# A change to a kernel

A Trainium2 kernel in raw Bass. Each change is traced through the code before it is run; then its result is given, and at the end why.

## The inputs

From the reference program:

~~~python
D_MODEL = 1024
BATCH = 1
SEQ = 256
DEPTH = 2
EPS = 1e-6
HEAD_DIM = 64
ROPE_THETA = 10000.0
BLOCK = 128
SWA_HEADS = 8
SWA_KV_HEADS = 2
SWA_WINDOW = BLOCK
DSA_HEADS = 8
DSA_KV_HEADS = 2
IDX_HEADS = 4
IDX_DIM = 64
DSA_TOPK = 256
RET_HEADS = 4
RET_KEY_DIM = 64
RET_VAL_DIM = 128
RET_CHUNK = 128
POOL_WINDOWS = (2, 4, 8, 16)
POOL_GROUP_DIM = 128
N_BRANCH = 4
BRANCH_WIDTH = 512
MEM_LEN = 256
X_HEADS = 4
X_HEAD_DIM = D_MODEL // X_HEADS
D_FF = (7 * D_MODEL) // 2
N_EXPERTS = 8
TOP_K = 2
IN_SIZES = (
    SWA_HEADS * HEAD_DIM, SWA_KV_HEADS * HEAD_DIM, SWA_KV_HEADS * HEAD_DIM,
    DSA_HEADS * HEAD_DIM, DSA_KV_HEADS * HEAD_DIM, DSA_KV_HEADS * HEAD_DIM,
    IDX_HEADS * IDX_DIM, IDX_DIM, IDX_HEADS,
    RET_HEADS * RET_KEY_DIM, RET_HEADS * RET_KEY_DIM, RET_HEADS * RET_VAL_DIM, RET_HEADS * RET_VAL_DIM,
    len(POOL_WINDOWS) * POOL_GROUP_DIM,
    N_BRANCH * D_MODEL,
)
D_IN = sum(IN_SIZES)
kernel_name = "hybrid_gated_parallel_mixer_block"
def setup_inputs(seed: int = 0) -> dict:
    key = jax.random.key(seed)
    ks = jax.random.split(key, 24)
    f32 = jnp.float32
    n_dense = (DEPTH + 1) // 2
    n_moe = DEPTH // 2
    n_pool = len(POOL_WINDOWS)
    xw = X_HEADS * X_HEAD_DIM
    def dense(k, shape, fan_in):
        return jax.random.normal(k, shape, f32) * (fan_in ** -0.5)
    def gain(k, shape, scale=0.02):
        return 1.0 + scale * jax.random.normal(k, shape, f32)
    return {
        "x": jax.random.normal(ks[0], (BATCH, SEQ, D_MODEL), f32),
        "mem": jax.random.normal(ks[1], (BATCH, MEM_LEN, D_MODEL), f32),
        "positions": jnp.arange(SEQ, dtype=jnp.int32)[None, :]
        + jax.random.randint(ks[2], (BATCH, 1), 0, 1024, dtype=jnp.int32),
        "norm_mix": gain(ks[3], (DEPTH, D_MODEL)),
        "w_in": dense(ks[4], (DEPTH, D_MODEL, D_IN), D_MODEL),
        "attn_sink": 0.5 * jax.random.normal(ks[5], (DEPTH, SWA_HEADS), f32),
        "w_branch": dense(ks[6], (DEPTH, N_BRANCH, BRANCH_WIDTH, D_MODEL), BRANCH_WIDTH),
        "w_out": dense(ks[7], (DEPTH, D_MODEL, D_MODEL), D_MODEL),
        "pool_w": dense(ks[8], (DEPTH, n_pool, POOL_GROUP_DIM, POOL_GROUP_DIM), POOL_GROUP_DIM),
        "pool_scale": gain(ks[9], (DEPTH, n_pool * POOL_GROUP_DIM), 0.1),
        "norm_cross": gain(ks[10], (DEPTH, D_MODEL)),
        "norm_mem": gain(ks[11], (DEPTH, D_MODEL)),
        "w_xq": dense(ks[12], (DEPTH, D_MODEL, xw), D_MODEL),
        "w_xkv": dense(ks[13], (DEPTH, D_MODEL, 2 * xw), D_MODEL),
        "w_xo": dense(ks[14], (DEPTH, xw, D_MODEL), xw),
        "norm_ffn": gain(ks[15], (DEPTH, D_MODEL)),
        "dense_w_gu": dense(ks[16], (n_dense, D_MODEL, 2 * D_FF), D_MODEL),
        "dense_w_down": dense(ks[17], (n_dense, D_FF, D_MODEL), D_FF),
        "router_w": dense(ks[18], (n_moe, D_MODEL, N_EXPERTS), D_MODEL),
        "moe_w_gu": dense(ks[19], (n_moe, N_EXPERTS, D_MODEL, 2 * D_FF), D_MODEL),
        "moe_w_down": dense(ks[20], (n_moe, N_EXPERTS, D_FF, D_MODEL), D_FF),
        "norm_final": gain(ks[21], (D_MODEL,)),
    }
def setup_inputs(seed=0):
    import zlib
    import numpy as np
    out = dict(_drawn_inputs(seed))
    spreads = {}
    factors = {'attn_sink': 4.372, 'norm_cross': 2.667, 'norm_final': 2.747}
    for name, (base, spread) in spreads.items():
        noise = np.random.default_rng([zlib.crc32(name.encode()), seed]).standard_normal(out[name].shape)
        drawn = base * np.exp(spread * noise) if base else spread * noise
        out[name] = __import__('jax').numpy.asarray(drawn.astype(out[name].dtype))
    for name, factor in factors.items():
        out[name] = (out[name] * factor).astype(out[name].dtype)
    return out
~~~

## The kernel

This version passes the check below. Parts that the changes do not touch are left out, as marked.

~~~python
import math
from contextlib import ExitStack
import numpy as np
import concourse.bass as bass
from concourse import mybir
F32 = mybir.dt.float32
F32R = mybir.dt.float32r
I32 = mybir.dt.int32
U32 = mybir.dt.uint32
ALU = mybir.AluOpType
ACT = mybir.ActivationFunctionType
AX = mybir.AxisListType
P = 128
EPS = 1e-6
ROPE_THETA = 10000.0
HEAD_DIM = 64
N_SEL = 64
NEG = -1.0e30
TAKEN = -3.0e38
TWO_PI = 2.0 * math.pi
PI2_A = 6.28125
PI2_B = 4059 / 2.0 ** 21
PI2_C = TWO_PI - PI2_A - PI2_B
TRIG_SINES = 4
TRIG_DECAY = 8
TRIG_REDUCED = 19
ROUTE_FIRST = 3
ROUTE_MEMBER = 10
ROUTE_COUNTED = 15
NO_SLOT = 1000.0
CAP = 96
GROUP = 32
GROUPS_X = CAP // GROUP
STRIPS = P // GROUP
ROUTE_IDS = 6
LIGHT = 4
JOB_ORDER = (0, 4, 1, 5, 2, 6, 3, 7)
SCATTER_AT = (1, 3)
FIRST_KEY = 8192.0
TURNED = [f"x{w}{n}" for w in "kq" for n in range(4)]
SLOTS = 6
CYCLE = 6
LEAD = 5
RING = 40960
RING_LEAD = 512
UNIT = 512
XUNITS = 2
# ... lines 48 to 53 stand in the diff
        self.blocks = ktiles // 4
        self.numbers = [None] * self.blocks
def plan_chunks():
    spec = [("pu", 8, 512), ("idx", 8, 324), ("bq", 8, 512), ("kv", 8, 512), ("aq", 8, 512),
            ("rqk", 8, 512), ("rv", 8, 512), ("rg", 8, 512)]
    for branch in "DCAB":
        for half in range(2):
            spec += [(f"gate{branch}{half}", 8, 512), (f"up{branch}{half}", 4, 512)]
    for names, kt in ((("xk0", "xk1"), 4), (("out0", "out1"), 8), (("xk2", "xk3", "xq0", "xq1", "xq2", "xq3"), 4),
                      (("xkv2", "xkv3", "xo0", "xo1"), 8)):
        spec += [(name, kt, 512) for name in names]
    chunks = [Chunk(name, kt, n, i % 2) for i, (name, kt, n) in enumerate(spec)]
    by_name = {c.name: c for c in chunks}
    order = []
    for c in chunks:
        if c.name in ("pu", "xo0"):
            pair = by_name["idx" if c.name == "pu" else "xo1"]
            order += [(c, 0), (pair, 0), (c, 1), (pair, 1)]
        elif c.name not in ("idx", "xo1"):
            order += [(c, i) for i in range(c.blocks)]
    for n, (c, i) in enumerate(order):
        c.numbers[i] = n
    return chunks, order
def plan_dense(units):
    order = [("g", 0, 0), ("u", 0, 0), ("g", 0, 1), ("u", 0, 1)]
    for u in range(1, units):
        order += [(w, u, i) for w in "gu" for i in range(2)] + [("d", u - 1, i) for i in range(2)]
    return order + [("d", units - 1, i) for i in range(2)]
class Signal:
    def __init__(self, sem, steps):
        self.sem, self.steps = sem, list(steps)
    def at(self, turn, step):
        return turn * len(self.steps) + (self.steps.index(step) + 1)
GROUPS = ["a0", "a1", "b0", "b1"]
def plan_job():
    return [(w, k) for w in "gu" for k in range(8)] + [("d", k) for k in range(sum(XW) // (P * ROWS))]
def block_floats(step):
    return 1024 * ROWS if step[0] == "d" else sum(XW)
def plan_ring(job, jobs, straddle=True):
    pieces, freed_by, before, at = [], [], [], 0
    for j in range(jobs):
        pieces.append([])
        freed_by.append([])
        for o, step in enumerate(job):
            size = block_floats(step)
            if not straddle and at + size > RING:
                at = 0
            here = [(at, min(at + size, RING))] + ([(0, at + size - RING)] if at + size > RING else [])
            at = (at + size) % RING
            pieces[j].append(here)
            freed_by[j].append(max([n for n, there in before if any(a < d and c < b for a, b in there for c, d in here)], default=None))
            before.append(((j, o), here))
    return pieces, freed_by
def plan_spare(job):
    pieces, freed_by = plan_ring(job, 1, straddle=False)
    return pieces[0], [n[1] if n else None for n in freed_by[0]]
def slab(v):
    return XW[v] // STRIPS
def small_uses(layer):
    uses = ["h0", "h1", "h2", "h3"]
    if layer == 0:
        uses += ["gains"]
    uses += ["pool0", "pool1", "pooly0", "pooly1", "tr_idx0", "tr_idx1"]
    if layer == 0:
        uses += ["w0", "w1", "w2", "w3"]
    uses += ["tr_bq0", "tr_bq1", "lg0a", "lg0b", "tr_kv0", "tr_kv1", "lg1a", "lg1b", "tr_aq0", "tr_aq1",
             "tr_rqk0", "tr_rqk1", "s_a0_0", "s_a0_1", "st0", "st1", "st2", "st3",
             "p_a0_0", "p_a0_1", "ro0", "ro1", "o_a0", "s_a1_0", "s_a1_1", "s_a1_2", "s_a1_3",
             "p_a1_0", "p_a1_1", "p_a1_2", "p_a1_3", "tC0", "tC1", "o_a1", "s_b0_0", "s_b0_1",
             "p_b0_0", "p_b0_1", "o_b0", "s_b1_0", "s_b1_1", "s_b1_2", "s_b1_3",
             "p_b1_0", "p_b1_1", "p_b1_2", "p_b1_3", "o_b1",
             "m0", "m1", "m2", "m3", "c0", "c1", "c2", "c3",
             "xs00", "xs10", "xp00", "xp10", "xs01", "xs11", "xt0", "xt1",
             "xp01", "xp11", "xt2", "xt3", "f0", "f1", "f2", "f3"]
    return uses
def build(nc, x_in, mem_in, positions, norm_mix, w_in, attn_sink, w_branch, w_out, pool_w, pool_scale,
          norm_cross, norm_mem, w_xq, w_xkv, w_xo, norm_ffn, dense_w_gu, dense_w_down, router_w,
          moe_w_gu, moe_w_down, norm_final, out):
    DEPTH, D = norm_mix.shape
    T = x_in.shape[1]
# ... lines 134 to 155 left out
    with ctx:
# ... lines 157 to 202 left out
        ones, triu, slots_iota = (pool_m1[:, i, :] for i in range(3))
# ... lines 204 to 210 left out
        iw = sb("iw", [P, NT, 4])
        smx = sb("smx", [P, 8])
        sm = sb("sm", [P, 8])
        snm = sb("snm", [P, 8])
        sds = sb("sds", [P, 8])
        ses = sb("ses", [P, 8])
        ssum = sb("ssum", [P, 8])
        sinv = sb("sinv", [P, 8])
        top8 = sb("top8", [P, 8])
        rss = sb("rss", [P, NT, 4])
        rrt = sb("rrt", [P, NT, 4])
        rrs = sb("rrs", [P, NT, 4])
        def f32_of(ap):
            return ap.bitcast(F32)
        def view(area, lo, *shape):
            n = int(np.prod(shape))
            names = "abcd"[:len(shape)]
            pat = f"p ({' '.join(names)}) -> p {' '.join(names)}"
            return area[:, lo:lo + n].rearrange(pat, **dict(zip(names, shape)))
        scores = view(area_a, 0, 8, T)
        rope1 = view(area_a, 0, NT, 512)
        rope2 = view(area_a, 1024, NT, 512)
        probs_t = view(area_b, 0, 16, P)
        pooled_t = view(area_b, 0, 4, T)
        relu_sb = view(area_b, 1024, 4, T)
        q_tok = view(area_b, 0, NT, D)
        k_tok = view(area_a, 0, NT, D)
        v_tok = o_buf[:, :, :, :].rearrange("p a t n -> p (a t n)").rearrange("p (t n) -> p t n", t=NT)
        decayed = tok[:, :, :].rearrange("p t d -> p (t d)")[:, 0:1536].rearrange("p (h n) -> p h n", h=4)
        xs_scores = view(area_a, 0, NT, 4, T)
        turned_sums = view(area_a, 0, 2, 2, T)
        mem_junk = view(heads_t[:, :, :].rearrange("p a t -> p (a t)"), 0, NT, D)
        kT_hi, qT_hi = view(heads_low, 0, 8, T), view(heads_low, 8 * T, 8, T)
        kT_lo, qT_lo = view(tok_low, 0, 8, T), view(rvg_low, 0, 8, T)
        v_hi = view(o_low, 0, NT, D)
        v_lo = [view(gate_low, 0, NT, 512), view(heads_low, 8 * T, NT, 512)]
        x_probs_hi = view(area_low, 2048, NT, 8, P)
        x_probs_lo = [view(heads_low, 4 * i * T, NT, 4, P) for i in range(2)]
        merged = tok
        hid = view(area_a, 0, NT, 512)
        silu_g = view(area_b, 0, NT, 512)
        flat_heads = heads_t[:, :, :].rearrange("p a t -> p (a t)")
        flat_mem = memT[:, :, :].rearrange("p k n -> p (k n)")
        y_sb = view(flat_heads, 2048, 2, 512)
        pick = view(flat_heads, 3072, NT, CAP)
        turned_pick = view(flat_heads, 3264, 2, T)
        pair_slots = flat_heads[:, 1792:2048]
        by_choice = view(work, 0, 2, NT, 2, JOBS_MAX + 1)
        job_slots = view(flat_heads, 3776, 2, NT, JOBS_MAX + 1)
        quartered = tok[:, :, :].rearrange("p t (b q i) -> p t q b i", b=KD, q=STRIPS)
        rt_area = view(flat_heads, 3840, 512)
        gate_pick = view(flat_heads, 3264, NT, 256)
        got = gate[:, :, :].rearrange("p t n -> p (t n)")
        final_gain = got
        group_sum = rt_area[:, 400:408]
        part_logits = work
        rt_diff, rt_exp = rt_area[:, 132:134], rt_area[:, 134:136]
        gained = flat_heads[:, 0:1024]
        rvg_flat = rvg[:, :, :, :].rearrange("p a t n -> p (a t n)")
        x_silu = [flat_heads[:, 0:896], flat_heads[:, 896:1792], rvg_flat[:, 1152:2048]]
        feed_t = [flat_mem[:, k * T:(k + 1) * T] for k in range(6)] + [flat_heads[:, (k + 8) * T:(k + 9) * T] for k in range(2)]
        o_flat = o_buf[:, :, :, :].rearrange("p a t n -> p (a t n)")
        x_t = view(o_flat, 512, GROUPS_X, KD, GROUP)
        turned_rows = view(o_flat, 1280, GROUPS_X, KD, GROUP)
        hidden0_t = view(flat_mem, 0, GROUPS_X, slab(0) // GROUP, GROUP)
        hidden1_t = view(rvg[:, :, :, :].rearrange("p a t n -> p (a t n)"), 0, GROUPS_X, slab(1) // GROUP, GROUP)
        slot_of = sb("slot_of", [P, NT, 8])
        job_row = sb("job_row", [P, JOBS_MAX + 1])
        slot_now = sb("slot_now", [P, 2, NT, 2])
        route_i = sb("route_i", [P, E + ROUTE_IDS + 1], I32)
        N_MORE = E + ROUTE_IDS
        gain_rows = area_b[0:16, 1024:1024 + P]
        more_rows = area_b[0:56, 1152:1152 + P]
        ang = view(area_b, 0, NT, 32)
        turns_f = view(area_b, 64, NT, 32)
        turns_i = area_b[:, 128:192].bitcast(I32).rearrange("p (a b) -> p a b", a=NT)
        red = view(area_b, 192, NT, 32)
        red2 = view(area_b, 256, NT, 32)
        over = view(area_b, 320, NT, 32)
        inv_freq = view(area_b, 384, 32)
        bank = [ctx.enter_context(nc.psum_tensor(f"bank{i}", [P, 512], F32)) for i in range(8)]
        gate_banks, up_banks = (bank[0:2], bank[2:4], bank[4:6]), (bank[6:8], bank[0:2], bank[2:4])
        down_banks, row_banks, pick_bank = bank[4:6], bank[6:8], bank[0]
        first_gather = [bank[4][:, 0:256], bank[5][:, 0:256], bank[6][:, 0:256], bank[7][:, 256:512]]
        logits, earlier_members = bank[7][:, 0:16], bank[7][:, 64:66]
        placed, members_of = bank[7][:, 80:96], bank[7][:, 96:112]
        def acc(c, t):
            return bank[2 * c.parity + t]
        def small(layer, name):
            return bank[4 + small_bank[layer][name]]
        x_landed = [sem(f"x_landed{part}") for part in range(3)]
        gains_landed = sem("gains_landed")
        more_landed = sem("more_landed")
        pos_landed = sem("pos_landed")
        first_landed = sem("first_landed")
        first_hi = sem("first_hi")
        first_lo = sem("first_lo")
        mem_landed = sem("mem_landed")
        inputs_landed = sem("inputs_landed")
        pool_w_landed = sem("pool_w_landed")
        final_landed = sem("final_landed")
        stored = sem("stored")
        raw_landed = [sem(f"raw_landed{i}") for i in range(SLOTS)]
        kv_landed = [sem(f"kv_landed{i}") for i in range(2)]
        up_landed = [sem(f"up_landed{i}") for i in range(2)]
        hi_done = sem("hi_done")
        lo_done = sem("lo_done")
        block_used = sem("block_used")
        expert_landed = [sem(f"expert_landed{i}") for i in range(len(JOB))]
        final_row_landed = [sem(f"final_row_landed{n}") for n in range(ROWS)]
        expert_used = sem("expert_used")
        up_halved = sem("up_halved")
        small_full = Signal(sem("small_full"), [f"{l} {s}" for l in range(DEPTH) for s in SMALL[l]])
        bank_free = [Signal(sem(f"bank_free{b}"), [f"{l} {s}" for l in range(DEPTH) for s in SMALL[l] if small_bank[l][s] == b])
                     for b in range(4)]
        acc_free = [Signal(sem(f"acc_free{q}"), [c.name for c in CHUNKS if c.parity == q and c.name not in ("bq", "aq", "rqk")]) for q in range(2)]
        consts_ready = sem("consts_ready")
        const_step = sem("const_step")
        trig_step = sem("trig_step")
        trig_dve = sem("trig_dve")
        setup_full = sem("setup_full")
        setup_free = sem("setup_free")
        norm_names = ["mix", "cross", "ffn"]
        norm_act = Signal(sem("norm_act"), [f"{n} {s}" for n in norm_names for s in ("sq", "root")])
        norm_dve = Signal(sem("norm_dve"), [f"{n} {s}" for n in norm_names for s in ("sq", "inv")])
        mem_act = Signal(sem("mem_act"), ["sq", "root"])
        mem_dve = Signal(sem("mem_dve"), ["sq", "inv"])
        tokens_act = sem("tokens_act")
        ends_act = Signal(sem("ends_act"), ["sq0", "root0", "sq1", "root1"])
        ends_dve = Signal(sem("ends_dve"), ["gained", "inv0", "inv1"])
        final_rows = sem("final_rows")
        last_rows = sem("last_rows")
        act_hi = Signal(sem("act_hi"), [f"h{i}" for i in range(4)] + ["pooly0", "pooly1", "tC0", "tC1", "tA0", "tA1",
                                        "tB0", "tB1", "mem 0", "mem 2", "mem 4", "mem 6", "m0", "m1", "m2", "m3"]
                        + [f"c{i}" for i in range(4)]
                        + ["xp00", "xp10", "xt0", "xt1", "xp01", "xp11", "xt2", "xt3"] + [f"f{i}" for i in range(4)])
        values_hi = Signal(sem("values_hi"), ["xkv2", "xkv3"])
        mem_split = Signal(sem("mem_split"), ["0", "2", "4", "6"])
        mem_scaled = sem("mem_scaled")
        turned_hi = Signal(sem("turned_hi"), TURNED)
        turned_lo = Signal(sem("turned_lo"), TURNED)
        mem_turned = Signal(sem("mem_turned"), ["w0", "w1", "w2", "w3"])
        ROPE_CHUNKS = ["idx", "bq", "kv", "aq", "rqk"]
        rope_mult = Signal(sem("rope_mult"), [f"{c}{t}" for c in ROPE_CHUNKS for t in range(NT)])
        rope_add = Signal(sem("rope_add"), [f"{c}{t}" for c in ROPE_CHUNKS for t in range(NT)])
        weigh = Signal(sem("weigh"), [f"{t} head{h}" for t in range(NT) for h in range(4)])
        rank = Signal(sem("rank"), [f"{t} {s}" for t in range(NT) for s in
                                    ["causal"] + [f"{w}{i}" for i in range(8) for w in ("top", "take")] + ["left", "mask"]])
        rank_alone = sem("rank_alone")
        wait_alone = sem("wait_alone")
        soft_dve = {g: Signal(sem(f"soft_dve_{g}"), ["max", "sunk", "shift", "sink shift", "total", "inv"]
                              if g[0] == "a" else ["max", "shift", "inv"]) for g in GROUPS}
        soft_normed = sem("soft_normed")
        branch_split = Signal(sem("branch_split"), ["A", "B"])
        soft_act = {g: Signal(sem(f"soft_act_{g}"), ["exp"] + (["sink exp"] if g[0] == "a" else [])) for g in GROUPS}
        ret_act = Signal(sem("ret_act"), ["squares", "root"])
        ret_dve = Signal(sem("ret_dve"), ["inv"])
        up_added = Signal(sem("up_added"), [f"{b}{h}" for b in "CAB" for h in range(2)])
        xsoft_dve = Signal(sem("xsoft_dve"), [f"{s}{i}" for i in range(2) for s in ("max", "shift0", "shift", "inv", "normed")])
        dense_tr = Signal(sem("dense_tr"), ["tr"])
        dense_silu = Signal(sem("dense_silu"), ["silu"])
        dense_hid = Signal(sem("dense_hid"), ["hid"])
        dense_hi = Signal(sem("dense_hi"), ["hi"])
        dense_lo = Signal(sem("dense_lo"), ["lo"])
        dense_acc = Signal(sem("dense_acc"), ["half0", "half1"])
        units = [str(v) for v in range(XUNITS)]
        ffn_silu = Signal(sem("ffn_silu"), [str(g) for g in range(GROUPS_X)])
# ... lines 378 to 380 left out
        first_x_act = sem("first_x_act")
        first_x_dve = sem("first_x_dve")
# ... lines 383 to 398 left out
        route_full = sem("route_full")
# ... lines 400 to 404 left out
        route_dve = sem("route_dve")
# ... lines 406 to 533 left out
        def _(sp):
# ... lines 535 to 585 left out
            def load_x(part, first, last):
                start(x[:, :, first:last], x_in[0, :, first:last].rearrange("(t p) d -> p t d", p=P), x_landed[part])
# ... lines 588 to 633 left out
        def _(gp):
# ... lines 635 to 711 left out
            step(gp.memset(ones, 1.0))
# ... lines 713 to 717 left out
            gp.affine_select(out=triu, in_=ones, compare_op=ALU.is_gt, fill=0.0, base=0,
# ... lines 719 to 734 left out
        def _(act):
# ... lines 736 to 889 left out
            def work(layer, name, i):
# ... lines 891 to 1008 left out
                elif at == ("xo1", 1):
# ... lines 1010 to 1012 left out
                    else:
# ... lines 1014 to 1018 left out
                        act.activation(part_logits[:, :], bank[0][:, 0:T], ACT.Copy).then_inc(groups_copied, 1)
# ... lines 1020 to 1026 left out
            def dense_work(which, u, i):
# ... lines 1028 to 1031 left out
                if which == "g" and i == 1:
# ... lines 1033 to 1037 left out
                    for t in range(NT):
                        ins = act.activation(silu_g[:, t, :], bank[t][:, :], ACT.Silu, scale=rs_ffn[:, t:t + 1])
# ... lines 1040 to 1047 left out
            def hidden_turned(u, first):
                act.wait_ge(dense_tr.sem, dense_tr.at(u, "tr"))
                for t in range(NT):
                    src = bank[first + t][:, :].rearrange("p (k n) -> p k n", k=4)
                    ins = act.activation(hidden_t(0, u)[:, :, t * P:(t + 1) * P], src, ACT.Copy)
                ins.then_inc(dense_hi.sem, 1)
            def expert_silu(j, first):
                act.wait_ge(expert_used, expert_done(j, U0 - 1))
                if not first:
# ... lines 1057 to 1063 left out
            def first_gathered(q):
                act.wait_ge(first_gathered_full, q + 1)
                for i, k in enumerate((2 * q, 2 * q + 1)):
                    got_k = first_gather[q][:, i * CAP:(i + 1) * CAP].rearrange("p (g n) -> p g n", g=GROUPS_X)
                    ins = act.activation(x_t[:, :, k, :], got_k, ACT.Copy, scale=gain_at(1, "ffn", k))
                ins.then_inc(first_x_act, 1)
            def expert_job(j, first, last=False):
                expert_silu(j, first)
# ... lines 1072 to 1148 left out
        def _(dve):
# ... lines 1150 to 1282 left out
            def rank_rounds(layer, t, first, last):
                w = work[:, 0:P * (t + 1)]
                for i in range(first, last):
# ... lines 1286 to 1452 left out
            def work_of(layer, name, i):
# ... lines 1454 to 1584 left out
                elif at == ("xo0", 1):
                    residual(layer, "xo0")
                    if layer:
                        dve.wait_ge(acc_free[CH["xo0"].parity].sem, acc_free[CH["xo0"].parity].at(layer, "xo0"))
                        dve.tensor_reduce(group_sum, ident[:, :].rearrange("p (g e) -> p e g", g=4)[:, 0:8, :], AX.X, ALU.add)
                        dve.memset(bank[0][:, 0:T], 0.0).then_inc(groups_zeroed, 1)
# ... lines 1591 to 1607 left out
            def hidden_split(u, first):
                dve.wait_ge(dense_hi.sem, dense_hi.at(u, "hi"))
                for t in range(NT):
                    cols = slice(t * P, (t + 1) * P)
                    src = bank[first + t][:, :].rearrange("p (k n) -> p k n", k=4)
                    ins = dve.tensor_tensor(hidden_t(1, u)[:, :, cols], src, f32_of(hidden_t(0, u)[:, :, cols]), ALU.subtract)
                ins.then_inc(dense_lo.sem, 1)
            def dense_work(which, u, i):
# ... lines 1616 to 1622 left out
                if which == "u" and i == 1:
# ... lines 1624 to 1627 left out
                    for t in range(NT):
                        ins = dve.scalar_tensor_tensor(out=hid[:, t, :], in0=bank[2 + t][:, :], scalar=rs_ffn[:, t:t + 1],
                                                       in1=silu_g[:, t, :], op0=ALU.mult, op1=ALU.mult)
                    ins.then_inc(dense_hid.sem, 1)
                if which == "d":
# ... lines 1633 to 1638 left out
                    for t in range(NT):
                        xs = x[:, t, i * 512:(i + 1) * 512]
                        ins = dve.tensor_tensor(xs, xs, bank[4 + 2 * i + t][:, :], ALU.add)
                    ins.then_inc(dense_acc.sem, 1)
            def expert_hidden(j, v, first):
                if v == 0:
                    dve.wait_ge(ffn_silu.sem, ffn_silu.at(j, str(GROUPS_X - 1)))
                    dve.wait_ge(up_halved, j + 1)
                    if not first:
# ... lines 1648 to 1669 left out
            def first_gathered(q):
                dve.wait_ge(first_gathered_full, q + 1)
                for i, k in enumerate((2 * q, 2 * q + 1)):
                    got_k = first_gather[q][:, i * CAP:(i + 1) * CAP].rearrange("p (g n) -> p g n", g=GROUPS_X)
                    ins = dve.tensor_scalar(x_t[:, :, k, :], got_k, gain_at(1, "ffn", k), None, ALU.mult)
                ins.then_inc(first_x_dve, 1)
# ... lines 1676 to 1690 left out
            def expert_job(j, first, last=False):
                if not first:
                    scattered(j - 1)
                picks(j)
                expert_hidden(j, 0, first)
                expert_turned(j, 0)
                expert_hidden(j, 1, first)
# ... lines 1698 to 1702 left out
            def last_scattered(t, half):
                dve.wait_ge(last_full, 2 * t + half + 1)
                xs = x[:, t, half * 512:(half + 1) * 512]
                dve.tensor_tensor(xs, xs, bank[2 * t + half][:, :], ALU.add).then_inc(last_added, 1)
            def step(ins):
                link(ins, route_dve)
# ... lines 1709 to 1712 left out
            member, places, junk = of_tokens(96), of_tokens(144), of_tokens(160)
# ... lines 1714 to 1724 left out
            def route():
                made[0] = 0
                scale_of_sums(rs_ffn, norm_dve, norm_act, 1, "ffn ")
                dve.wait_ge(route_full, 1)
# ... lines 1729 to 1734 left out
                dve.wait_ge(route_full, 2)
# ... lines 1736 to 1739 left out
            def route_members():
# ... lines 1741 to 1745 left out
                step(dve.tensor_tensor(member, chosen[:, :, 0, :], chosen[:, :, 1, :], ALU.add))
                assert made[0] == ROUTE_MEMBER, made
# ... lines 1748 to 1752 left out
            def route_slots():
                step(dve.tensor_scalar(places, member, -NO_SLOT, NO_SLOT, ALU.mult, ALU.add))
                dve.wait_ge(route_full, 3)
                step(dve.tensor_tensor(slot_of[:, :, :], places, placed.rearrange("p (t e) -> p t e", t=NT), ALU.add))
                step(dve.tensor_copy(count, members_of[:, 0:8]))
                step(dve.tensor_tensor(slot_of[:, 1, :], slot_of[:, 1, :], count, ALU.add))
                step(dve.tensor_tensor(count, members_of[:, 8:16], count, ALU.add))
# ... lines 1760 to 1837 left out
            dve.tensor_copy(gains[:, 0:16], bank[0][:, 0:16]).then_inc(setup_free, 1)
# ... lines 1839 to 1897 left out
        def _(pe):
# ... lines 1899 to 1904 left out
            def consume(b, stationary, k0, dsts, n, first, last, low=in_place_lo, between=None, signal_rows=False):
# ... lines 1906 to 1908 left out
                for t, dst in enumerate(dsts):
                    if t and between is not None:
                        between()
                    for kt in range(4):
                        if opening and t == 0:
                            opening_piece(kt)
                        ins = product(dst[:, 0:n], stationary, k0 + kt, slice(t * P, (t + 1) * P), b, low(b), kt, n,
                                      first and kt == 0, last and kt == 3)
# ... lines 1917 to 1964 left out
            def outs_of(layer, g):
# ... lines 1966 to 1969 left out
                for k in range(t + 1):
                    for r in range(2):
                        rows = slice(r * 64, r * 64 + 64)
                        first = r * 4 * (t + 1) + k
                        ins = pe.matmul(b[rows, :].rearrange("p (h n) -> p h n", h=4), v_ab[:, k, which, rows],
                                        probs_t[:, first:first + 3 * (t + 1) + 1:t + 1, :], start=(k == 0), stop=(k == t))
# ... lines 1976 to 2192 left out
            def keep_clock(n, into=2):
                for k in range(n):
                    pe.matmul(bank[into][:, :].rearrange("p (k n) -> p k n", k=2), rvg_low[:, 0:P], rvg_low[:, 0:UNIT].rearrange("p (k n) -> p k n", k=2),
                              start=True, stop=True)
            def router_products(half):
# ... lines 2198 to 2203 left out
                for g in range(4):
                    ins = pe.matmul(bank[0][32 * g:32 * g + 8, 0:T], rw[:, 4 * half + g, :], feed_t[4 * half + g],
# ... lines 2206 to 2208 left out
            def router_logits():
# ... lines 2210 to 2213 left out
                ins.then_inc(route_full, 1)
# ... lines 2215 to 2232 left out
                pe.wait_ge(lo_done, number(b) + (1 + SLOTS))
                wh, wl = turned_view(w_hi, b), turned_view(low_in_place, b)
                for k0 in (0, 4):
                    if k0 and c.name == "xk0":
                        pe.wait_ge(mem_split.sem, mem_split.at(layer, "6"))
                    elif k0 and c.name == "xq0":
                        emptied(layer, "c3")
                    for j in range(2):
                        cols = slice(j * P, (j + 1) * P)
                        whole, high = acc(c, j)[:, :].rearrange("p (a n) -> p a n", a=2), acc(c, j)[:, 0:T]
                        steps = [(part, k) for part in ((0, 1) if k0 == 0 else (1, 0)) for k in range(k0, k0 + 4)]
                        for part, k in steps:
                            if part:
                                ins = pe.matmul(high, wl[:, k, cols], moving[:, 0, k, :], start=False, stop=False)
                            else:
                                ins = pe.matmul(whole, wh[:, k, cols], moving[:, 0:2, k, :], start=(k == 0), stop=(k == KD - 1))
                ins.then_inc(block_used, 1)
            def mix_block(layer, c, i):
                ready(layer, c.name, i)
                at = CHUNKS.index(c)
                if at >= 2 and i == 0:
                    released(layer, CHUNKS[at - 2].name)
                stationary, k0 = stationary_of(c.name)
                if c.name in TURNED:
                    turned_products(layer, c, chunk_block(layer, c, i), stationary)
                    after(layer, c.name, i)
                    return
                consume(chunk_block(layer, c, i), stationary, k0 + 4 * i, [acc(c, t) for t in range(NT)], c.n,
                        i == 0, i == c.blocks - 1, between=lambda: within(layer, c.name, i),
                        signal_rows=(layer, c.name, i) == (DEPTH - 1, "xo1", 1))
                after(layer, c.name, i)
            def turn_hidden(u, first):
                pe.wait_ge(dense_hid.sem, dense_hid.at(u, "hid"))
                for t in range(NT):
                    for k in range(4):
                        ins = pe.transpose(bank[first + t][:, k * P:(k + 1) * P], hid[:, t, k * P:(k + 1) * P], ident[:, :])
                ins.then_inc(dense_tr.sem, 1)
            def dense_within(which, u, i):
                if (which, u, i) == ("d", UNITS - 2, 1):
                    turn_hidden(UNITS - 1, 0)
                elif (which, u, i) == ("d", UNITS - 1, 1):
                    mix_rows(0)
            def dense_unit_block(which, u, i):
                b = dense_block(which, u, i)
                if which == "d":
                    if i == 0:
                        pe.wait_ge(dense_lo.sem, dense_lo.at(u, "lo"))
                    if u:
                        pe.wait_ge(dense_acc.sem, dense_acc.at(u - 1, f"half{i}"))
                    consume(b, stat1, 4 * (u % 2), [bank[4 + 2 * i + t] for t in range(NT)], UNIT, True, True,
                            between=lambda: dense_within(which, u, i))
                    return
                if u and i == 0:
                    if which == "g":
                        pe.wait_ge(dense_silu.sem, dense_silu.at(u - 1, "silu"))
                    else:
                        pe.wait_ge(dense_hid.sem, dense_hid.at(u - 1, "hid"))
                if u == 0 and which == "g":
                    emptied(0, "f3" if i else "f1")
                consume(b, stat0, 4 * i, [bank[2 * "gu".index(which) + t] for t in range(NT)], UNIT, i == 0, i == 1)
                if which == "g" and i == 1 and u:
                    if u >= 2:
                        pe.wait_ge(dense_acc.sem, dense_acc.at(u - 2, "half0"))
                    turn_hidden(u - 1, 4)
                if (which, u, i) == ("g", 0, 0):
                    feed_rows(0, 1)
            def up_products(j, o, g, v):
                which, k = JOB[o]
                dst = (gate_banks if which == "g" else up_banks)[g][v]
                b, hi = 4 * v, 4 * v + slab(v) // P
                while b < hi:
                    at = ring_at(j, o, b * UNIT)
                    n = min(hi - b, (RING - at) // UNIT)
                    w = ring[:, at:at + n * UNIT].rearrange("p (b q c) -> p q b c", q=STRIPS, c=GROUP * ROWS)
                    cols = slice((b - 4 * v) * P, (b - 4 * v + n) * P)
                    for q in range(STRIPS):
                        ins = pe.matmul(dst[rows_of(q), cols], x_t[:, g, k, :], w[:, q, :, :], start=(k == 0), stop=(k == KD - 1))
                    b += n
                return ins
            def up_block(j, o, groups, first):
                for g in range(groups):
                    if o == G0 and g == 2:
                        if first:
                            pe.wait_ge(first_x_dve, 1)
                        else:
                            pe.wait_ge(y_copied_act, j)
                            pe.wait_ge(y_copied_dve, j)
                    if o == U0 and g:
                        pe.wait_ge(ffn_silu.sem, ffn_silu.at(j, str(g - 1)))
                    for v in range(XUNITS):
                        ins = up_products(j, o, g, v)
                ins.then_inc(expert_used, 1)
            def up_blocks_by_half(j, groups):
                for v in range(XUNITS):
                    for o in range(D0 - UP_TAIL, D0):
                        if v == 0:
                            pe.wait_ge(expert_landed[o], expert_in(j, o))
                        for g in range(groups):
                            ins = up_products(j, o, g, v)
                        if v:
                            ins.then_inc(expert_used, 1)
                        elif o == D0 - 1:
                            ins.then_inc(up_halved, 1)
            def down_products(j, o, groups):
                v, m0 = (0, (o - D0) * ROWS) if o < D1 else (1, (o - D1) * ROWS)
                hidden = (hidden0_t, hidden1_t)[v]
                opens, ends = o == D0, o == len(JOB) - 1
                for n in range(ROWS):
                    if by_row(j, o):
                        pe.wait_ge(final_row_landed[n], 16)
                    for h in range(2):
                        for a in range(2):
                            at = ring_at(j, o, n * D + h * 512)
                            ins = pe.matmul(down_banks[0][rows_of(2 * h + a), :], hidden[:, a, m0 + n, :], ring[:, at:at + 512],
                                            start=(opens and n == 0), stop=(ends and n == ROWS - 1))
                    if groups < GROUPS_X or n % 2 == 0:
                        continue
                    for a in range(2):
                        for h in range(2):
                            at = ring_at(j, o, (n - 1 + a) * D + h * 512)
                            ins = pe.matmul(down_banks[1][rows_of(2 * h + a), :], hidden[:, 2, m0 + n - 1 + a, :], ring[:, at:at + 512],
                                            start=(opens and n == 1), stop=(ends and n == ROWS - 1))
                ins.then_inc(expert_used, 1)
            def expert_ready(j, o, first):
                if o == G0 and not first:
                    pe.wait_ge(x_scaled, j)
                    pe.wait_ge(pick_copied, j)
                elif first and o < U0 and o % 2 == 0:
                    q = o // 2
                    pe.wait_ge(first_x_dve if q % 2 else first_x_act, q // 2 + 1)
                elif first and o == U0:
                    pe.wait_ge(route_dve, ROUTE_COUNTED)
                elif o == U0:
                    pe.wait_ge(scatter_added, j * (2 * NT))
                elif o == D0:
                    pe.wait_ge(ffn_tr.sem, ffn_tr.at(j, "0"))
                    if not first:
                        pe.wait_ge(y_copied_act, j)
                        pe.wait_ge(y_copied_dve, j)
                elif o == D1:
                    pe.wait_ge(ffn_tr.sem, ffn_tr.at(j, "1"))
                if not by_row(j, o):
                    pe.wait_ge(expert_landed[o], expert_in(j, o))
            def gather(q):
                for i, kt in enumerate((2 * q, 2 * q + 1)):
                    for t in range(NT):
                        ins = pe.matmul(first_gather[q][:, i * CAP:(i + 1) * CAP], tok[:, t, kt * P:(kt + 1) * P],
                                        pick[:, t, :], start=(t == 0), stop=(t == NT - 1))
                ins.then_inc(first_gathered_full, 1)
            def rows_of_next(j, groups):
                pe.wait_ge(picks_made, j + 1)
                pe.wait_ge(ffn_hid.sem, ffn_hid.at(j, "1"))
                for g in range(groups):
                    for t in range(NT):
                        for q in range(STRIPS):
                            ins = pe.matmul(row_banks[g // 2][rows_of(q), g % 2 * 256:g % 2 * 256 + 256], pick[:, t, rows_of(g)],
                                            quartered[:, t, q, :, :], start=(t == 0), stop=(t == NT - 1))
                ins.then_inc(rows_full, 1)
                for b in range(2):
                    for t in range(NT):
                        at = (2 * b + t) * P
                        ins = pe.transpose(pick_bank[:, at:at + P], gate_pick[:, t, b * P:(b + 1) * P], ident[:, :])
                ins.then_inc(pick_turned, 1)
            def scatter(t, banks, full, groups):
                for b in range(groups - 1):
                    for h in range(2):
                        rows = slice(64 * h, 64 * h + 64)
                        ins = pe.matmul(banks[h][:, :], turned_pick[rows, b, t * P:(t + 1) * P], y_sb[rows, b, :],
                                        start=(b == 0), stop=(b == groups - 2))
                        if b == groups - 2:
                            ins.then_inc(full, 1)
            def outputs_ready(j):
                pe.wait_ge(y_copied_act, j + 1)
                pe.wait_ge(y_copied_dve, j + 1)
                pe.wait_ge(pick_copied, j + 1)
            def scatter_last(j, groups):
# ... lines 2409 to 2414 stand in the diff
                        up_blocks_by_half(j, groups)
# ... lines 2416 to 2421 stand in the diff
                        down_products(j, o, groups)
                    if o in SCATTER_AT and not first:
                        t = SCATTER_AT.index(o)
                        if t == 0:
                            outputs_ready(j - 1)
                        else:
                            pe.wait_ge(scatter_added, j * (2 * NT) - 2)
                        scatter(t, row_banks, scatter_full, groups_before)
                    if o == PICKS_AT:
                        rows_of_next(j, groups_next)
            pe.sem_inc(block_used, SLOTS)
            pe.wait_ge(consts_ready, 1)
            pe.wait_ge(gains_landed, 16)
            pe.transpose(bank[0][:, 0:16], gain_rows, ident[0:16, 0:16]).then_inc(setup_full, 1)
            for q in range(2):
                pe.wait_ge(x_landed[q], 16)
                rows_t(0, f"h{q}", x, q)
            pe.wait_ge(setup_free, 1)
            for layer in range(DEPTH):
                for c, i in ORDER:
                    mix_block(layer, c, i)
                if layer == 0:
                    for step in DENSE:
                        dense_unit_block(*step)
            first_member, member = rt_area[:, 0:NT], rt_area[:, 96:112]
            pe.wait_ge(route_dve, ROUTE_FIRST)
            pe.matmul(earlier_members, triu, first_member, start=True, stop=False)
            pe.matmul(earlier_members[:, 1:NT], ones, first_member[:, 0:1], start=False, stop=True).then_inc(route_full, 1)
            keep_clock(4, 0)
            pe.wait_ge(tokens_act, 1)
# ... lines 2452 to 2461 stand in the diff
            pe.wait_ge(routed, 1)
            n_more = pe.value_load(route_i[0:1, N_MORE:N_MORE + 1], min_val=0, max_val=ROUTE_IDS)
            expert_job(E - 1, False, groups_of[E - 1], groups_of[E - 2], GROUPS_X)
            with pe.If(n_more < 1):
                scatter_last(E - 1, groups_of[E - 1])
            with pe.If(n_more > 0):
                with pe.Fori(0, n_more) as k:
                    expert_job(k + E, False)
                scatter_last(n_more + (E - 1), GROUPS_X)
_INS = ["x", "mem", "positions", "norm_mix", "w_in", "attn_sink", "w_branch", "w_out", "pool_w", "pool_scale",
        "norm_cross", "norm_mem", "w_xq", "w_xkv", "w_xo", "norm_ffn", "dense_w_gu", "dense_w_down", "router_w",
        "moe_w_gu", "moe_w_down", "norm_final"]
def kernel(**inputs):
    import numpy as _np
    import concourse.bacc as _bacc
    from concourse import mybir as _mybir
    from concourse.bass_utils import run_bass_kernel_spmd as _run
    nc = _bacc.Bacc("TRN2", target_bir_lowering=False, num_devices=1, dynamic_dma_scratch_size=1024)
    arrays, args = {}, []
    for name in _INS:
        a = _np.ascontiguousarray(inputs[name])
        arrays[f"in_{name}"] = a
        args.append(nc.dram_tensor(f"in_{name}", a.shape, _mybir.dt.from_np(a.dtype), kind="ExternalInput").ap())
    args.append(nc.dram_tensor("out_0", inputs["x"].shape, _mybir.dt.float32, kind="ExternalOutput").ap())
    build(nc, *args)
    r = _run(nc, [arrays], core_ids=[0])
    return r.results[0]["out_0"]
~~~

## The check

Each version is built for the chip and then run in the instruction-level simulator with its race detector on. The run must end, and the outputs must be finite and agree with the reference within bounds. A version can fail by a data race, a semaphore race, a deadlock, NaN or inf, wrong values, a read of memory that it has not written, or a refusal by the build. The simulator fills memory that was never written with NaN and refuses most reads of bytes that still belong to an earlier tile. The race detector takes semaphore waits and drains, with what follows from them, as order. Queue order serves between TensorE's matmuls and transposes, except in the row-tile case below; on another engine it does not order a compute instruction's write after an earlier compute instruction's read, whatever the distance. It also counts as data races, when nothing orders them, two engines on one PSUM bank and 32-partition quadrant, reads included; two matmuls from different row tiles of one tiling mode into one bank and quadrant; and two Pool instructions in which different Q7 cores both read or both write the same 16 partitions, the cores being counted from each operand's start partition. A wait on an engine's compute instruction covers its earlier compute instructions. Most reads of SBUF or PSUM bytes last written under another tensor's name are refused, padding included.

## Change 1, to the kernel above

~~~diff
--- before.py
+++ after.py
@@ -48,6 +48,7 @@
 XW = [2048, 1536]
 ROWS = 4
 UP_TAIL = 3
+COUNTS_AT = 2
 class Chunk:
     def __init__(self, name, ktiles, n, parity):
         self.name, self.ktiles, self.n, self.parity = name, ktiles, n, parity
@@ -2409,6 +2410,10 @@
                 outputs_ready(j)
                 for t in range(NT):
                     scatter(t, bank[2 * t:2 * t + 2], last_full, groups)
+            def count_members():
+                pe.wait_ge(route_dve, ROUTE_MEMBER)
+                pe.matmul(placed, triu, member, start=True, stop=True)
+                pe.matmul(members_of, ones, member, start=True, stop=True).then_inc(route_full, 1)
             def expert_job(j, first, groups=GROUPS_X, groups_before=GROUPS_X, groups_next=GROUPS_X):
                 for o in range(len(JOB)):
                     if o == D0 - UP_TAIL:
@@ -2416,6 +2421,8 @@
                     if D0 - UP_TAIL <= o < D0:
                         continue
                     expert_ready(j, o, first)
+                    if first and o == COUNTS_AT:
+                        count_members()
                     if o < D0:
                         up_block(j, o, groups, first)
                     else:
@@ -2452,10 +2459,6 @@
             pe.wait_ge(pick_ready, 1)
             for q in range(4):
                 gather(q)
-                if q == 2:
-                    pe.wait_ge(route_dve, ROUTE_MEMBER)
-                    pe.matmul(placed, triu, member, start=True, stop=True)
-                    pe.matmul(members_of, ones, member, start=True, stop=True).then_inc(route_full, 1)
             groups_of = [GROUPS_X - (JOB_ORDER[j] >= E - LIGHT) for j in range(E)] + [GROUPS_X]
             for j in range(E - 1):
                 expert_job(j, j == 0, groups_of[j], groups_of[j - 1], groups_of[j + 1])
~~~

### Trace

1. Hunks in order.
 - Hunk 1 adds the constant `COUNTS_AT = 2`.
 - Hunk 2 adds `count_members()`: a wait on `route_dve`, two matmuls into `placed` (`bank[7][:, 80:96]`) and `members_of` (`bank[7][:, 96:112]`), and the increment on `route_full`.
 - Hunk 3 calls it in the first job when `o == COUNTS_AT`, after `expert_ready`.
 - Hunk 4 deletes the same three lines from the gather loop, where they ran after `gather(2)` and before `gather(3)`.

2. Names and operands. `count_members` closes over `member`, bound by `first_member, member = rt_area[:, 0:NT], rt_area[:, 96:112]` before any job runs. `triu` and `ones` are SBUF, and the output is 16 fp32 columns of one bank. The matmuls are unchanged and legal. The DVE writes `member` at the step ending in `assert made[0] == ROUTE_MEMBER`, and `pe.wait_ge(route_dve, ROUTE_MEMBER)` travels with the reads.

3. Where the PE stands at o=2. By `plan_job`, o=0..7 are the gate steps k=0..7, so o=2 is a gate step.
 - o=0: q=0, wait `first_x_act >= 1`. Group 2 of `up_block` waits `first_x_dve >= 1`.
 - o=1: odd, so only the weights are awaited.
 - o=2: q=1, wait `first_x_dve >= 1`, then `route_dve >= 10`, then the matmuls into bank 7.
 - o=4: q=2, `first_x_act >= 2`. o=6: q=3, `first_x_dve >= 2`.
 Gate steps write banks 0 to 5 through `gate_banks`, so they do not overwrite `placed`.

4. Do the later up products overwrite the counts too early? Group 0 of `up_banks` is `bank[6:8]`, first written at U0=8. That step waits `route_dve >= ROUTE_COUNTED`, 15. From 10, `route_slots` has five visible steps: places, slot_of, copy of count, slot_of second tile, second count. They make 15, and the reads of `placed` and `members_of` are inside them. That side is closed.

5. Who else uses bank 7 around o=2? `first_gather` gives q=3 `bank[7][:, 256:512]`. By the parity in `expert_ready`, q=3 is signalled by `first_x_dve`, so the DVE reads bank 7 in `first_gathered(3)`: `got_k = first_gather[q][...]` feeding `dve.tensor_scalar(x_t[:, :, k, :], got_k, ...)`. It waits `first_gathered_full >= 4` and its end raises `first_x_dve` from 1 to 2. The PE's write at o=2 has waited only for 1, which covers q=1 in bank 5.

6. Could `route_dve >= 10` cover that read? In the earlier code the PE waited for 10 before `gather(3)`, and `first_gathered(3)` needs `gather(3)`. A `member` step behind `first_gathered(3)` would have deadlocked a passing kernel, so `member` comes earlier on the DVE. The wait therefore says nothing about q=3.

7. Could the DVE run `route_slots` first, so that `route_full >= 3` orders its q=3 read after the counts? The call order on the DVE is left out. In the passing version, though, `gather(3)` wrote bank 7 directly after `route_full` reached 3, with no PE wait between. A `route_slots` that read `placed` with only `route_full >= 3` would have conflicted with that write. The printed wait able to prevent this is `first_gathered_full >= 4`, in `first_gathered(3)`. So `first_gathered(3)` stands before the `placed` read, and its bank 7 read has no wait on the moved matmuls.

8. Result of 5 to 7: PE writes to bank 7 columns 80 to 111 and DVE reads of columns 256 to 447, on all partitions, have no order between them. The Trainium skill's PSUM page says a TensorE write and a VectorE read collide on one bank and quadrant even at disjoint columns, and that the hardware does not stall. The waits that would order them come at o=6.

9. Remaining places. A hang is not seen: the PE at o=2 needs `first_x_dve >= 1` and `member`, while the DVE's q=1 and q=3 reads need only gathers already issued. The increment count of `route_full` stays three. The `start=True` clears has-written bits of bank 7, but `gather(3)` has closed its groups, so values are not harmed that way. The DVE's later read of `placed` is ordered by `route_full >= 3`.

10. Weighing: the one fault is the unordered bank 7 access between the moved counting matmuls and `first_gathered(3)`, present by the waits on every schedule. It rests on the DVE order inferred in step 7. The forecast is a data race, a PSUM bank conflict.

Verdict before the run: it fails with a data race (chance of passing: 9 in 100).

### Result

The version failed with a data race.

~~~text
PsumBankConflict: PSUM bank conflict (core 0): PE WRITE(bank7) and the earlier DVE READ(bank7) both use PSUM bank 7, partitions 0-31, and nothing orders them: the earlier instruction is DVE instruction #799 and engine PE is only synchronized with DVE instructions through #797.
Prior Instruction I-4805 : DVE MaxIndex wait:S[route_dve]>=6 out=[dt.uint32@heads_t_set+3880:[[4352, 128], [1, 8]]] in=[dt.float32@heads_t_set+3864:[[4352, 128], [1, 8]], dt.float32@bank7_set+8:[[512, 128], [1, 8]]]  update:S[route_dve]++1
Current Instruction I-10631 :  PE Matmult out=[dt.float32@bank7_set+256:[[512, 128], [1, 96]]] in=[dt.float32@heads_t_set+3072:[[4352, 128], [1, 96]], dt.float32@tok_set+768:[[2048, 128], [1, 128]]] start_tensor_calc=True stop_tensor_calc=False tile_size=(128, 128) tile_position=(0, 0) 
~~~

## Why change 1 failed

Another version passed the same check. Against the failing version:

~~~diff
--- before.py
+++ after.py
@@ -48,7 +48,7 @@
 XW = [2048, 1536]
 ROWS = 4
 UP_TAIL = 3
-COUNTS_AT = 2
+COUNTS_AT = 1
 class Chunk:
     def __init__(self, name, ktiles, n, parity):
         self.name, self.ktiles, self.n, self.parity = name, ktiles, n, parity
@@ -292,7 +292,7 @@
         bank = [ctx.enter_context(nc.psum_tensor(f"bank{i}", [P, 512], F32)) for i in range(8)]
         gate_banks, up_banks = (bank[0:2], bank[2:4], bank[4:6]), (bank[6:8], bank[0:2], bank[2:4])
         down_banks, row_banks, pick_bank = bank[4:6], bank[6:8], bank[0]
-        first_gather = [bank[4][:, 0:256], bank[5][:, 0:256], bank[6][:, 0:256], bank[7][:, 256:512]]
+        first_gather = [bank[4][:, 0:256], bank[5][:, 0:256], bank[6][:, 0:256], bank[4][:, 0:256]]
         logits, earlier_members = bank[7][:, 0:16], bank[7][:, 64:66]
         placed, members_of = bank[7][:, 80:96], bank[7][:, 96:112]
         def acc(c, t):
@@ -2314,7 +2314,7 @@
                 for g in range(groups):
                     if o == G0 and g == 2:
                         if first:
-                            pe.wait_ge(first_x_dve, 1)
+                            pe.wait_ge(first_x_dve, 2)
                         else:
                             pe.wait_ge(y_copied_act, j)
                             pe.wait_ge(y_copied_dve, j)
@@ -2375,6 +2375,8 @@
                 if not by_row(j, o):
                     pe.wait_ge(expert_landed[o], expert_in(j, o))
             def gather(q):
+                if q == 3:
+                    pe.wait_ge(first_x_act, 1)
                 for i, kt in enumerate((2 * q, 2 * q + 1)):
                     for t in range(NT):
                         ins = pe.matmul(first_gather[q][:, i * CAP:(i + 1) * CAP], tok[:, t, kt * P:(kt + 1) * P],
~~~

The message names the pair: `PE Matmult` I-10631 writes `bank7_set+256`, 96 columns wide, from `tok_set+768`. That is `gather(3)`, whose first kt is 6 and 6·128 = 768. The earlier DVE `MaxIndex` I-4805 reads `bank7_set+8`, the second half of `logits`. It waits `route_dve` >= 6 and then increments it.

In the passing kernel `pe.wait_ge(route_dve, ROUTE_MEMBER)`, i.e. 10, stood after `gather(2)` and so also held back `gather(3)`. The change moved it into the first job, after all four gathers. The last printed `route_dve` wait before the gathers is `ROUTE_FIRST`, 3. By the message the PE covers DVE instructions only through #797, and the read is #799.

The repair puts q=3 in `bank[4][:, 0:256]`, so no gather touches bank 7. Bank 4 is shared with q=0, so `pe.wait_ge(first_x_act, 1)` precedes `gather(3)`. Group 2's gate products use `bank[4:6]`, so they now wait `first_x_dve` >= 2. This is a cure, not a silencing.

The rule comes from the message and the skill's PSUM page: a TensorE write and a VectorE read in one bank and quadrant collide even at disjoint columns. A chip is harmed if the two overlap in time; whether they would is not run.

The trace in hindsight. The outcome was right by a wrong cause. Steps 5 to 8 decided it with the counting matmuls against `first_gathered(3)`; the message names `gather(3)` against a DVE read of `logits`, before any job begins.

Step 10 is false: "the one fault is the unordered bank 7 access between the moved counting matmuls and `first_gathered(3)`". The reported fault is another one. Step 2 has the wait travel "with the reads", and step 6 notes it stood before `gather(3)`; neither asks what else it guarded.

The trace's own pair was not run, since the check stopped earlier. It rests on a DVE call order that is left out (step 7). Step 4's count of 15 also passes over left-out lines. The passing version lacks that pair: q=3 is in bank 4.

To carry over. When a wait moves later together with the matmuls that follow it, check every TensorE write it used to precede, here `gather(3)`, against other engines' reads of the same PSUM bank and quadrant, at any columns.
